# A change to a kernel

A Trainium2 kernel in raw Bass. Each change is traced through the code before it is run; then its result is given, and at the end why.

## The inputs

From the reference program:

~~~python
D_MODEL = 1024
BATCH = 1
SEQ = 512
DEPTH = 2
CHUNK = 64
N_EVEN = (DEPTH + 1) // 2
N_ODD = DEPTH // 2
GLA_HEADS = 4
GLA_DK = 64
GLA_DV = 128
GLA_GATE_RANK = 16
GLA_TAU = 16.0
SWA_Q_HEADS = 8
SWA_KV_HEADS = 2
SWA_HEAD_DIM = 64
SWA_WINDOW = 128
SWA_WINDOW_CHUNKS = SWA_WINDOW // CHUNK
ROPE_THETA = 10000.0
GDN_HEADS = 8
GDN_DK = 128
GDN_DV = 128
CONV_K = 4
CONV_CH = 2 * GDN_HEADS * GDN_DK + GDN_HEADS * GDN_DV
D_FF = ((8 * D_MODEL + 3 * 256 - 1) // (3 * 256)) * 256
ALPHA = (2 * DEPTH) ** 0.25
BETA_INIT = (8 * DEPTH) ** -0.25
LN_EPS = 1e-5
RMS_EPS = 1e-6
EVEN_WIDTHS = (GLA_HEADS * GLA_DK, GLA_HEADS * GLA_DK, GLA_HEADS * GLA_DV, GLA_GATE_RANK,
               GLA_HEADS * GLA_DV, SWA_Q_HEADS * SWA_HEAD_DIM, SWA_KV_HEADS * SWA_HEAD_DIM,
               SWA_KV_HEADS * SWA_HEAD_DIM)
EVEN_IN = sum(EVEN_WIDTHS)
EVEN_MIX = GLA_HEADS * GLA_DV + SWA_Q_HEADS * SWA_HEAD_DIM
ODD_WIDTHS = (CONV_CH, GDN_HEADS, GDN_HEADS, GDN_HEADS * GDN_DV)
def setup_inputs(seed: int = 0) -> dict:
    key = jax.random.key(seed)
    ks = jax.random.split(key, 24)
    f32 = jnp.float32
    nrm = lambda kk, shape, scale: jax.random.normal(kk, shape, f32) * scale
    dt0 = jnp.exp(jax.random.uniform(ks[10], (N_ODD, GDN_HEADS), f32, math.log(1e-3), math.log(1e-1)))
    return {
        'x': nrm(ks[0], (BATCH, SEQ, D_MODEL), 1.0),
        'ev_w_in': nrm(ks[1], (N_EVEN, D_MODEL, EVEN_IN), D_MODEL ** -0.5),
        'ev_gla_w_a2': nrm(ks[2], (N_EVEN, GLA_GATE_RANK, GLA_HEADS * GLA_DK), GLA_GATE_RANK ** -0.5),
        'ev_gla_b_a': nrm(ks[3], (N_EVEN, GLA_HEADS * GLA_DK), 0.1),
        'ev_gla_norm_g': 1.0 + nrm(ks[4], (N_EVEN, GLA_HEADS * GLA_DV), 0.02),
        'ev_swa_sinks': nrm(ks[5], (N_EVEN, SWA_Q_HEADS), 1.0),
        'ev_w_out': nrm(ks[6], (N_EVEN, EVEN_MIX, D_MODEL), BETA_INIT * EVEN_MIX ** -0.5),
        'od_w_in': nrm(ks[7], (N_ODD, D_MODEL, ODD_IN), D_MODEL ** -0.5),
        'od_conv_w': nrm(ks[8], (N_ODD, CONV_K, CONV_CH), CONV_K ** -0.5),
        'od_a_log': jnp.log(jax.random.uniform(ks[9], (N_ODD, GDN_HEADS), f32, 1.0, 16.0)),
        'od_dt_bias': dt0 + jnp.log(-jnp.expm1(-dt0)),
        'od_norm_g': 1.0 + nrm(ks[11], (N_ODD, GDN_DV), 0.02),
        'od_w_out': nrm(ks[12], (N_ODD, ODD_MIX, D_MODEL), BETA_INIT * ODD_MIX ** -0.5),
        'ffn_w_gate': nrm(ks[13], (DEPTH, D_MODEL, D_FF), D_MODEL ** -0.5),
        'ffn_w_up': nrm(ks[14], (DEPTH, D_MODEL, D_FF), D_MODEL ** -0.5),
        'ffn_w_down': nrm(ks[15], (DEPTH, D_FF, D_MODEL), BETA_INIT * D_FF ** -0.5),
        'ln1_g': 1.0 + nrm(ks[16], (DEPTH, D_MODEL), 0.02),
        'ln1_b': nrm(ks[17], (DEPTH, D_MODEL), 0.02),
        'ln2_g': 1.0 + nrm(ks[18], (DEPTH, D_MODEL), 0.02),
        'ln2_b': nrm(ks[19], (DEPTH, D_MODEL), 0.02),
    }
def setup_inputs(seed=0):
    import zlib
    import numpy as np
    out = dict(_drawn_inputs(seed))
    spreads = {}
    factors = {'ev_gla_w_a2': 3.332,
     'ev_gla_b_a': 8.0,
     'ev_gla_norm_g': 8.0,
     'ev_swa_sinks': 8.0,
     'od_norm_g': 67.017}
    for name, (base, spread) in spreads.items():
        noise = np.random.default_rng([zlib.crc32(name.encode()), seed]).standard_normal(out[name].shape)
        drawn = base * np.exp(spread * noise) if base else spread * noise
        out[name] = jnp.asarray(drawn.astype(out[name].dtype))
    for name, factor in factors.items():
        out[name] = (out[name] * factor).astype(out[name].dtype)
    return out
~~~

## The kernel

This version passes the check below. Parts that the changes do not touch are left out, as marked.

~~~python
from contextlib import ExitStack
import numpy as np
import concourse.bass as bass
from concourse import mybir
F32 = mybir.dt.float32
F32R = mybir.dt.float32r
I32 = mybir.dt.int32
ALU = mybir.AluOpType
ACT = mybir.ActivationFunctionType
AX = mybir.AxisListType.X
P = 128
D = 1024
SEQ = 512
NT = SEQ // P
KD = D // P
CH = 64
NC = SEQ // CH
DFF = ((8 * D + 3 * 256 - 1) // (3 * 256)) * 256
KF = DFF // P
# ... lines 20 to 22 left out
GH, GDK, GDV, GRANK, TAU = 4, 64, 128, 16, 16.0
QH, KVH, HD = 8, 2, 64
# ... lines 25 to 34 left out
SQ0 = GR0 + GH * GDV
# ... lines 36 to 39 left out
WCOLS = 2048
LEVELS = (1, 2, 4, 8, 16, 32, 64)
QK_AFTER = 2
def shape_constants():
# ... lines 44 to 57 left out
    keep = np.broadcast_to((np.arange(SEQ) % CH != 0).astype(np.float32), (P, SEQ))
    return {
        "c_eye": np.eye(P, dtype=np.float32),
        "c_upto": upto,
        "c_odd": np.ascontiguousarray(np.concatenate([(neg_t == 0.0).astype(np.float32), neg_t, pos_l, levels], 1)),
        "c_rope": np.ascontiguousarray(rope),
        "c_keep": np.ascontiguousarray(keep),
    }
def weight_plan(A):
    blocks = []
    def add(name, w, k0, nk, c0, width):
        view = w[k0 * P:(k0 + nk) * P, c0:c0 + width].rearrange("(k p) n -> p k n", p=P)
        blocks.append((name, k0, nk, width, view))
    def add_tm(name, w, kt, c0, width):
        k0 = 0
        while k0 < kt:
            nk = (kt - k0) % 4 or 4
            add(name, w, k0, nk, c0, width)
            k0 += nk
    ev, od = A["ev_w_in"][0], A["od_w_in"][0]
    def ffn(layer):
        g, u, d = (A[n][layer] for n in ("ffn_w_gate", "ffn_w_up", "ffn_w_down"))
        for f in range(0, KF, 2):
            add(("gate", layer, f), g, 0, KD, f * P, 256)
# ... lines 82 to 89 stand in the diff
    add_tm(("gv",), ev, KD, GV0, 512)
    add_tm(("gr",), ev, KD, GR0, 512)
    for half in range(2):
        add_tm(("mix", 0, half), A["ev_w_out"][0], KD, half * 512, 512)
    ffn(0)
    for part, c0 in ((1, OK0), (0, OQ0), (2, OV0)):
        for n in range(0, KD, 2):
            add(("conv", part * KD + n), od, 0, KD, c0 + n * P, 256)
    for half in range(2):
        add_tm(("og", half), od, KD, OG0 + half * 512, 512)
    for half in range(2):
        add_tm(("mix", 1, half), A["od_w_out"][0], KD, half * 512, 512)
    ffn(1)
    return blocks
# ... lines 104 to 109 left out
FILLED = set(FILLERS.values()) | set(TAIL_FILLERS[0]) | set(TAIL_FILLERS[1])
OG_ORDER = [FILLERS[k] for k in sorted(FILLERS) if FILLERS[k][0] == "og"]
def unit_plan():
    u = []
    tiles = range(NT)
    def ln(i):
        u.extend(("xT", i, k) for k in range(KD))
    def ffn(layer):
        for f in range(0, KF, 2):
# ... lines 119 to 126 stand in the diff
    u += [("a2", 0), ("a2", 1)] + [("gv", t) for t in tiles]
    for t in tiles:
        u += [("score", t, 0), ("score", t, 1), ("kd", t), ("gr", t), ("gattn", t), ("gstate", t, 0), ("gout", t),
# ... lines 130 to 133 left out
    u += [("mix", 0, half, t) for half in range(2) for t in tiles if ("mix", 0, half, t) not in FILLED]
    ln(1)
    ffn(0)
    ln(2)
    for i, n in enumerate(CONV_ORDER):
# ... lines 139 to 147 left out
    for t in tiles:
# ... lines 149 to 164 left out
    u += [("mix", 1, half, t) for half in range(2) for t in tiles if ("mix", 1, half, t) not in FILLED]
    ln(3)
    ffn(1)
    return {key: i for i, key in enumerate(u)}
def trunk_kernel(nc, A, out):
    blocks = weight_plan(A)
    NB = len(blocks)
    unit = unit_plan()
    first_block = {}
    for b, blk in enumerate(blocks):
        first_block.setdefault(blk[0], b)
    ctx = ExitStack()
    with ctx:
        base = (nc.sbuf_base + 63) // 64 * 64
        here = [base]
        def sb(name, shape, dt=F32, at=None):
            size = (int(np.prod(shape[1:])) * 4 + 31) // 32 * 32
            off = here[0] if at is None else at
            if at is None:
                here[0] += size
            assert off + size <= nc.sbuf_usable_end, (name, off + size)
            return nc.alloc_sbuf_tensor_at(name, shape, dt, offset=off)
        w_raw = sb("w_raw", [P, 2, WCOLS])
        w_hi = sb("w_hi", [P, 2, WCOLS], F32R)
# ... lines 189 to 195 stand in the diff
        convw = sb("convw", [P, CONV_K * 3 * KD])
        sinks = sb("sinks", [P, QH])
        a_log = sb("a_log", [P, GDN_H])
# ... lines 199 to 202 left out
        rstd = sb("rstd", [P, NT])
# ... lines 204 to 216 left out
        s_max = sb("s_max", [P, QH])
        s_snk = sb("s_snk", [P, QH])
        s_den = sb("s_den", [P, QH])
        g_mu = sb("g_mu", [P, GH])
        g_var = sb("g_var", [P, GH])
        ARENA = here[0]
        q_pad = sb("q_pad", [P, GH, SEQ])
        g_q = sb("g_q", [P, 2, SEQ])
        g_k = sb("g_k", [P, 2, SEQ])
        g_kd = sb("g_kd", [P, 2, SEQ])
# ... lines 227 to 233 stand in the diff
        g_norm = sb("g_norm", [P, GH * GDV])
        g_at = sb("g_at", [P, GH, P])
        g_kdt = sb("g_kdt", [P, 2, P])
# ... lines 237 to 239 left out
        r_tmp = sb("r_tmp", [P, 4, QH, RH])
        s_v = sb("s_v", [P, NT, KVH * HD])
        s_vsh = sb("s_vsh", [P, NT, KVH * HD])
        s_qT = sb("s_qT", [P, QH // 2, SEQ])
        s_kT = sb("s_kT", [P, 2 * KVH, CH + SEQ])
        q_rot_at = here[0]
        q_rot = sb("q_rot", [P, NT, QH * HD])
        k_pad = sb("k_pad", [P, NT, 2 * KVH, P])
        s_p = sb("s_p", [P, 2, 512], at=q_rot_at)
        s_pT = sb("s_pT", [P, 2, 512], at=q_rot_at + 4096)
        o_tm = sb("o_tm", [P, 2, D], at=q_rot_at + 8192)
        here[0] = ARENA
        h_hi = sb("h_hi", [P, KF, SEQ], F32R)
        h_lo = sb("h_lo", [P, KF, SEQ], F32R)
        ln_rows = sb("ln_rows", [P, 2, D])
        f_ab = sb("f_ab", [P, 4, SEQ])
        rows_at = ARENA + 2 * KF * SEQ * 4
        vec_rows = sb("vec_rows", [P, P], at=rows_at)
        conv_rows = sb("conv_rows", [P, P], at=rows_at + 512)
        here[0] = ARENA
        qkv = sb("qkv", [P, 3 * KD, SEQ])
        gate_s = sb("gate_s", [P, NT, D])
        o_upto = sb("o_upto", [P, P])
# ... lines 263 to 268 left out
        ba_raw = sb("ba_raw", [P, KD, P], at=here[0])
        ba_hi = sb("ba_hi", [P, KD, P], F32R, at=here[0] + KD * P * 4)
        ba_lo = sb("ba_lo", [P, KD, P], F32R, at=here[0] + 2 * KD * P * 4)
        ba_fm = sb("ba_fm", [BA, SEQ], at=here[0])
# ... lines 273 to 279 left out
        OO = sb("OO", [P, GDN_H, P])
        banks = [ctx.enter_context(nc.psum_tensor(f"bank{i}", [P, 512], F32)) for i in range(8)]
        def sem(name):
            return ctx.enter_context(nc.semaphore(name))
# ... lines 284 to 290 stand in the diff
        w_used = sem("w_used")
        consts = sem("consts")
        zeroed = sem("zeroed")
        def bank(key):
            return banks[unit[key] % 8]
        def full(e, key):
            if e is nc.vector or e is nc.scalar:
                e.drain()
            e.wait_ge(bank_full[unit[key] % 8], unit[key] // 8 + 1)
        def taken(e, key):
# ... lines 301 to 309 stand in the diff
        count = 0
        for b, (name, k0, nk, width, _) in enumerate(blocks):
            last = b + 1 == NB or blocks[b + 1][0] != name
# ... lines 313 to 318 left out
            else:
                key = {"skv": ("skv", NT - 1), "sq": ("sq", NT - 1), "gv": ("gv", NT - 1), "gr": ("gr", NT - 1),
                       "gq": ("gq", 1), "gk": ("gk", 1), "ga": ("ga",)}.get(name[0])
# ... lines 322 to 324 left out
                    key = ("conv", name[1] + 1)
                elif key is None:
# ... lines 327 to 333 stand in the diff
            "ba_landed", "ba_hi_ready", "ba_lo_ready", "ba_exp", "ba_mid", "g_ready", "dec_ready", "dec_exp", "conv_raw", "conv_silu",
            "conv_sq", "rn_ready", "gu_ready", "e_ready", "ga_arg", "gt_arg", "ga_exp", "gt_exp", "gate_ready", "eye_ready", "s0_ready", "o_sq",
# ... lines 336 to 350 left out
        tile_cols = [slice(t * P, (t + 1) * P) for t in range(NT)]
        hsl = [slice(0, Q4), slice(Q4, GDN_H)]
        N_CONST, N_CONST_ODD = 15, 4
        @block_.sync
        def _(sp):
# ... lines 356 to 369 stand in the diff
            small.append((vec_rows[64:66, :], A["ev_gla_b_a"].rearrange("l (k p) -> (l k) p", p=P)))
            small.append((conv_rows[0:96, :], A["od_conv_w"][0].rearrange("c (n p) -> (c n) p", p=P)))
            small.append((sinks[:, :], A["ev_swa_sinks"][0:1, :].broadcast_to([P, QH])))
            small.append((a_log[:, :], A["od_a_log"][0:1, :].broadcast_to([P, GDN_H])))
            small.append((dt_bias[:, :], A["od_dt_bias"][0:1, :].broadcast_to([P, GDN_H])))
            small.append((onorm_row[:, :], A["od_norm_g"][0:1, :].broadcast_to([P, P])))
            small.append((g_a2[:, :], A["ev_gla_w_a2"][0]))
            small.append((g_keep[:, :], A["c_keep"]))
            small.append((g_norm[:, :], A["ev_gla_norm_g"][0:1, :].broadcast_to([P, GH * GDV])))
            small.append((rope[:, :, :, :], A["c_rope"].rearrange("p (t c r) -> p t c r", t=NT, c=2)))
            for dst, src in small:
                sp.dma_start(dst, src).then_inc(consts, 16)
            assert len(small) == N_CONST
            def load_until(b):
                while at[0] < b:
                    load_block(at[0])
                    at[0] += 1
            def load_ln(i):
                g, v = (("ln1_g", "ln1_b"), ("ln2_g", "ln2_b"))[(i + 1) % 2]
                layer = (i - 1) // 2
                for j, nm in enumerate((g, v)):
# ... lines 391 to 396 stand in the diff
            load_until(first_block[("down", 0, 1)])
            sp.wait_ge(s["x_affine"], 2 * NT)
            load_ln(2)
            load_until(first_block[("gate", 1, 0)] + 1)
            taken(sp, ("oT", 1, NT - 1, 1))
            load_ln(3)
            load_until(first_block[("down", 1, 1)])
            sp.wait_ge(s["x_affine"], 6 * NT)
            load_ln(4)
            load_until(NB)
            for t in range(NT):
                sp.wait_ge(y_ready[t], 2)
                sp.dma_start(out[0, t * P:(t + 1) * P, :], x_tm[:, t, :]).then_inc(s["out_sent"], 16)
            sp.wait_ge(s["out_sent"], 16 * NT)
# ... lines 411 to 420 stand in the diff
                for k in range(1, KD, 2):
# ... lines 422 to 432 stand in the diff
            affine, turned = {}, {}
            for i, name in ((1, ("gate", 0, 0)), (2, ("conv", KD)), (3, ("gate", 1, 0))):
# ... lines 435 to 465 left out
            def delta_rule():
# ... lines 467 to 469 left out
                for t in range(NT):
                    for hg in range(2):
                        taken(pool, ("drow", t, hg))
                        pool.tensor_tensor(GT[:, hsl[hg], :], GU[:, hsl[hg], :],
                                           o_negt[:, :].unsqueeze(1).broadcast_to([P, 4, P]), ALU.add)\
# ... lines 475 to 485 left out
                    for name in (("og", 1), ("mix", 1, 0)):
                        if t == SPLIT_IN[name]:
                            split_lo(first_block[name])
                            split_lo(first_block[name] + 1)
# ... lines 490 to 496 stand in the diff
                if b == first_block[("gr",)] + 1:
                    for t in range(NT):
# ... lines 499 to 501 left out
                if b in turned:
                    low_parts(turned[b])
                    if turned[b] == 2:
                        pool.wait_ge(s["ba_hi_ready"], 1)
                        pool.tensor_tensor(ba_lo[:, :, :], ba_raw[:, :, :], ba_hi[:, :, :].bitcast(F32), ALU.subtract)\
                            .then_inc(s["ba_lo_ready"], 1)
                if b in affine:
                    i, t = affine[b]
                    n = 2 * (NT * (i - 1) + t)
                    full(pool, ("xT", i, KD - 1))
                    pool.wait_ge(s["ln_landed"], 32 * i)
                    pool.tensor_tensor(x_tm[:, t, :], x_tm[:, t, :], ln_rows[:, 0, :], ALU.mult)\
                        .then_inc(s["x_affine"], 1)
                    pool.wait_ge(s["x_affine"], n + 1)
                    pool.tensor_tensor(x_tm[:, t, :], x_tm[:, t, :], ln_rows[:, 1, :], ALU.add)\
# ... lines 517 to 519 left out
            pool.wait_ge(s["ln_landed"], 32 * 4)
            for t in range(NT // 2):
                pool.wait_ge(s["z_norm"], NT * 3 + t + 1)
                pool.tensor_tensor(x_tm[:, t, :], x_tm[:, t, :], ln_rows[:, 0, :], ALU.mult).then_inc(y_ready[t], 1)
                pool.wait_ge(y_ready[t], 1)
                pool.tensor_tensor(x_tm[:, t, :], x_tm[:, t, :], ln_rows[:, 1, :], ALU.add).then_inc(y_ready[t], 1)
        @block_.scalar
        def _(act):
            steps = [0]
            split = [0]
            def link(ins):
                steps[0] += 1
                ins.then_inc(s["act_step"], 1)
                act.wait_ge(s["act_step"], steps[0])
# ... lines 534 to 551 stand in the diff
                for t in range(NT):
                    act.wait_ge(s["ln_var"], NT * (i - 1) + t + 1)
                    act.activation(rstd[:, t:t + 1], mv[:, t, 1:2], ACT.Sqrt, bias=eps[:, 0:1])\
                       .then_inc(s["ln_stat"], 1)
            def round_o(layer, t):
                for i in range(2):
                    full(act, ("oT", layer, t, i))
                    act.activation(x_hi[:, 4 * i:4 * i + 4, tile_cols[t]], fm4(("oT", layer, t, i)),
                                   ACT.Copy).then_inc(s["o_hi_ready"], 1)
            def ffn(layer):
                for f in range(0, KF, 2):
                    b = first_block[("gate", layer, f)]
                    split_to(b + 1)
                    for j in range(2):
# ... lines 566 to 568 left out
                        take(act.activation(f_ab[:, j, :], bank(("gate", layer, f + j))[:, :], ACT.Silu),
                             ("gate", layer, f + j))
                    split_to(b + 2)
                    for j in range(2):
                        taken(act, ("up", layer, f + j))
                        act.activation(h_hi[:, f + j, :], f_ab[:, 2 + j, :], ACT.Copy).then_inc(s["h_hi_ready"], 1)
# ... lines 575 to 588 stand in the diff
            split_to(first_block[("gk",)])
            for n in range(2):
                full(act, ("gq", n))
                take(act.activation(g_q[:, n, :], bank(("gq", n))[:, :], ACT.Copy, scale=GDK ** -0.5), ("gq", n))
            split_to(first_block[("ga",)])
            for n in range(2):
                full(act, ("gk", n))
                take(act.activation(g_k[:, n, :], bank(("gk", n))[:, :], ACT.Copy), ("gk", n))
            split_to(first_block[("gv",)])
            full(act, ("ga",))
            take(act.activation(g_ga[:, :], bank(("ga",))[0:GRANK, :], ACT.Copy), ("ga",))
            split_to(first_block[("gv",)] + 1)
            for t in range(NT):
                full(act, ("qT", t))
                take(act.activation(s_qT[:, :, tile_cols[t]], fm4(("qT", t)), ACT.Copy), ("qT", t))
                full(act, ("kT", t))
                take(act.activation(s_kT[:, :, CH + t * P:CH + (t + 1) * P], fm4(("kT", t)), ACT.Copy), ("kT", t))
            act.wait_ge(s["a2_mid"], 2)
            link(act.activation(g_e[:, :, :], g_kd[:, :, :], ACT.Exp))
# ... lines 608 to 654 left out
            for dst, c0, n in ((o_upto, 0, P), (o_negt, P, P), (o_posl, 2 * P, P)):
                act.dma_start(dst[:, :], A["c_odd"][:, c0:c0 + n]).then_inc(consts, 16)
# ... lines 657 to 660 left out
            act.activation(ba_hi[:, :, :], ba_raw[:, :, :], ACT.Copy).then_inc(s["ba_hi_ready"], 1)
# ... lines 662 to 749 left out
            split_to(NB - 1)
            layer_norm(4)
        @block_.vector
        def _(dve):
            steps = [0]
            def link(ins):
                steps[0] += 1
                ins.then_inc(s["dve_step"], 1)
                dve.wait_ge(s["dve_step"], steps[0])
            def k4(key):
                return bank(key)[:, :].rearrange("p (k n) -> p k n", k=4)
# ... lines 761 to 764 left out
            def round_x(i):
                gcol = 32 * ((i + 1) % 2) + 8 * ((i - 1) // 2)
                def low(k):
                    dve.wait_ge(s["x_hi_ready"], KD * i + k + 1)
                    dve.tensor_tensor(x_lo[:, k, :], f_ab[:, k % 4, :], x_hi[:, k, :].bitcast(F32), ALU.subtract)\
                       .then_inc(s[("x_lo_even", "x_lo_odd")[k % 2]], 1)
                for k in range(KD):
                    full(dve, ("xT", i, k))
# ... lines 773 to 787 stand in the diff
                    cols = x_hi[:, 4 * i:4 * i + 4, tile_cols[t]].bitcast(F32)
                    take(dve.tensor_tensor(x_lo[:, 4 * i:4 * i + 4, tile_cols[t]], k4(("oT", layer, t, i)), cols,
                                           ALU.subtract), ("oT", layer, t, i))
            def layer_norm(i, group, layer):
                def normalise(t):
                    dve.wait_ge(s["ln_stat"], NT * (i - 1) + t + 1)
                    link(dve.reciprocal(rstd[:, t:t + 1], rstd[:, t:t + 1]))
                    if i == 4 and t >= NT // 2:
                        dve.wait_ge(s["ln_landed"], 32 * 4)
                        dve.scalar_tensor_tensor(x_tm[:, t, :], x_tm[:, t, :], mv[:, t, 0:1], ln_rows[:, 0, :],
                                                 ALU.subtract, ALU.mult).then_inc(y_ready[t], 1)
                        dve.wait_ge(y_ready[t], 1)
                        dve.scalar_tensor_tensor(x_tm[:, t, :], x_tm[:, t, :], rstd[:, t:t + 1], ln_rows[:, 1, :],
                                                 ALU.mult, ALU.add).then_inc(y_ready[t], 1)
                        return
                    dve.tensor_scalar(x_tm[:, t, :], x_tm[:, t, :], mv[:, t, 0:1], rstd[:, t:t + 1],
                                      ALU.subtract, ALU.mult).then_inc(s["z_norm"], 1)
                for half in range(2):
                    for t in range(NT):
                        if (group, layer, half, t) not in FILLED:
                            add_sublayer(i, group, layer, half, t)
                        if half:
                            dve.wait_ge(s["half_stats"], 2 * NT * (i - 1) + NT + t + 1)
                            dve.bn_aggr(mv[:, t, :], stats[:, t, :, :].rearrange("p a b -> p (a b)"))\
                               .then_inc(s["ln_var"], 1)
                            if t:
                                normalise(t - 1)
                normalise(NT - 1)
            def add_sublayer(i, group, layer, half, t):
# ... lines 817 to 822 stand in the diff
                taken(dve, key)
                dve.bn_stats(stats[:, t, half, :], cols).then_inc(s["half_stats"], 1)
            def ffn(layer):
                for f in range(KF):
                    n = layer * KF + f
                    taken(dve, ("gate", layer, f))
                    full(dve, ("up", layer, f))
                    take(dve.tensor_tensor(f_ab[:, 2 + f % 2, :], bank(("up", layer, f))[:, :], f_ab[:, f % 2, :],
                                           ALU.mult), ("up", layer, f))
# ... lines 832 to 840 stand in the diff
            def rotate(src, dst, t, heads):
                cos = over_heads(rope[:, t, 0, :], heads)
                sin = over_heads(rope[:, t, 1, :], heads)
                a, b, c, d = (r_tmp[:, i, 0:heads, :] for i in range(4))
                dve.tensor_tensor(a, src[:, :, 0:RH], cos, ALU.mult)
                dve.tensor_tensor(b, src[:, :, RH:HD], sin, ALU.mult)
                dve.tensor_tensor(c, src[:, :, RH:HD], cos, ALU.mult)
                link(dve.tensor_tensor(d, src[:, :, 0:RH], sin, ALU.mult))
# ... lines 849 to 854 stand in the diff
                last = rotate(src, even[:, :, 0, 0:HD], t, KVH)
                take(last, ("skv", t))
                taken(dve, ("skv", t))
                dve.tensor_copy(even[:, :, 1, HD:P], even[:, :, 0, 0:HD]).then_inc(s["k_rotated"], 1)
# ... lines 859 to 868 stand in the diff
                     ("a2", n))
                taken(dve, ("a2", n))
# ... lines 871 to 873 left out
            link(dve.scalar_tensor_tensor(g_kd[:, :, :], g_B[:, :, :], 0.0, g_e[:, :, :], ALU.min, ALU.subtract))
            for n in range(2):
                dve.tensor_tensor_scan(g_B[:, n, :], g_keep[:, :], g_kd[:, n, :], 0.0, ALU.mult, ALU.add)\
# ... lines 877 to 879 left out
            for n in range(2):
                bv = g_B[:, n, :].rearrange("p (c l) -> p c l", l=CH)
                ins = dve.tensor_tensor(s_p[:, n, :].rearrange("p (c l) -> p c l", l=CH),
                                        bv[:, :, CH - 1:CH].broadcast_to([P, NC, CH]), bv, ALU.subtract)
            ins.then_inc(s["g_gate"], 1)
            dve.wait_ge(s["g_exp"], 1)
            taken(dve, ("gq", 1))
            for e in range(2):
                rows = slice(e * GDK, (e + 1) * GDK)
# ... lines 889 to 897 left out
            for t in range(NT):
# ... lines 899 to 940 left out
                sq = r_tmp[:, 0:2, :, :].rearrange("p a b c -> p (a b c)")
                link(dve.tensor_tensor(sq, o_tm[:, t % 2, 0:512], o_tm[:, t % 2, 0:512], ALU.mult))
                dve.tensor_reduce(g_var[:, :], heads4(sq), AX, ALU.add).then_inc(s["o_var"], 1)
# ... lines 944 to 967 left out
            for i, n in enumerate(CONV_ORDER):
# ... lines 969 to 971 left out
                for back in range(1, CONV_K):
                    tap = (CONV_K - 1 - back) * 3 * KD + n
                    dst = conv_acc(i)[:, back:]
# ... lines 975 to 1019 left out
            def out_square_sum(t):
                for hg in range(2):
                    dve.wait_ge(s["o_sq"], 2 * t + hg + 1)
                    dve.tensor_reduce(oms[:, hsl[hg]], M1[:, hsl[hg], :], AX, ALU.add).then_inc(s["ov_ready"], 1)
# ... lines 1024 to 1028 left out
            for t in range(NT):
# ... lines 1030 to 1118 left out
                for hg in H if t < NT - 1 else ():
                    key = ("kv", t, hg)
                    full(dve, key)
                    for h in range(4 * hg, 4 * hg + 4):
                        ins = dve.scalar_tensor_tensor(ST[:, h, :], ST[:, h, :], edl[:, h:h + 1],
                                                       k4(key)[:, h % 4, :], ALU.mult, ALU.add)
# ... lines 1125 to 1132 left out
            round_x(3)
# ... lines 1134 to 1136 left out
        def _(pe):
            def fill(key):
# ... lines 1139 to 1141 left out
                return bank(key)
            def done(ins, key):
                ins.then_inc(bank_full[unit[key] % 8], 1)
            def mm3(out_ap, st, mv_, start, stop):
                pe.matmul(out_ap, st[0], mv_[0], start=start, stop=False)
# ... lines 1147 to 1155 stand in the diff
                return tuple(w[:, b % 2, at_:at_ + width] for w in (w_hi, w_lo))
            def xcols(k, cols):
                return x_hi[:, k, cols], x_lo[:, k, cols]
            def hcols(k, cols):
                return h_hi[:, k, cols], h_lo[:, k, cols]
            ALL = slice(0, SEQ)
            def fm_block(b, keys, fresh=None, width=P):
# ... lines 1163 to 1165 left out
                for n, k in steps:
                    if n == 0:
                        weights_there(b, k)
                    if fresh is not None and n == 0:
                        low_part_there(pe, fresh, k)
                    ps = fill(keys[n]) if k == 0 else bank(keys[n])
# ... lines 1172 to 1174 left out
            def tm_group(name, wait_k, src=xcols, kt=KD, in_turn=False, tiles=range(NT)):
                b = first_block[name]
                while b < NB and blocks[b][0] == name:
                    _, k0, nk, width, _v = blocks[b]
                    steps = [(kk, t) for kk in range(nk) for t in tiles]
                    if in_turn and k0 + nk == kt:
                        steps = [(kk, t) for t in tiles for kk in range(nk)]
                    waited = -1
                    for kk, t in steps:
                        if kk > waited:
                            weights_there(b, kk)
                            wait_k(k0 + kk)
                            waited = kk
                        key = (*name, t)
                        ps = fill(key) if k0 + kk == 0 else bank(key)
                        ins = mm3(ps[:, 0:width], src(k0 + kk, tile_cols[t]), weights(b, kk, 0, width),
                                  k0 + kk == 0, k0 + kk == kt - 1)
                        if k0 + kk == kt - 1:
                            done(ins, key)
                    if k0 + nk < kt:
                        ins.then_inc(w_used, 1)
                    b += 1
            def no_wait(k):
# ... lines 1198 to 1208 left out
                done(ins, key)
            def filler(t, place):
                if (t, place) in FILLERS:
# ... lines 1212 to 1221 stand in the diff
                        if t == NT - 1:
                            done(ins, ("xT", i, k))
            def turn_o(layer, t):
                for i in range(2):
# ... lines 1226 to 1231 left out
                    for j in range(4):
                        k = 4 * i + j
                        src = o_tm[:, t % 2, k * P:(k + 1) * P] if layer == 0 else OO[:, k, :]
                        ins = pe.transpose(ps[:, j * P:(j + 1) * P], src, eye[:, :])
                    done(ins, ("oT", layer, t, i))
            def mix_and_norm(layer):
                def have(k):
                    taken(pe, ("oT", layer, NT - 1, k // 4))
                for half in range(2):
                    tiles = [t for t in range(NT) if ("mix", layer, half, t) not in FILLED]
                    tm_group(("mix", layer, half), have, in_turn=half == 1, tiles=tiles)
                turn_x(2 * layer + 1)
            def ffn(layer):
                for f in range(0, KF, 2):
                    fresh = 2 * layer + 1 if f == 0 else None
                    b = first_block[("gate", layer, f)]
                    fm_block(b, [("gate", layer, f), ("gate", layer, f + 1)], fresh)
                    fm_block(b + 1, [("up", layer, f), ("up", layer, f + 1)])
                def have(k):
# ... lines 1251 to 1264 stand in the diff
            for t in range(NT):
                ps = fill(("qT", t))
                taken(pe, ("sq", t))
                for j in range(4):
                    ins = pe.transpose(ps[:, j * P:(j + 1) * P], q_rot[:, t, j * P:(j + 1) * P], eye[:, :])
# ... lines 1270 to 1272 left out
                for j in range(4):
                    ins = pe.transpose(ps[:, j * P:(j + 1) * P], k_pad[:, t, j, :], eye[:, :])
# ... lines 1275 to 1279 left out
            tm_group(("gv",), no_wait)
# ... lines 1281 to 1405 left out
            for t in range(NT):
# ... lines 1407 to 1479 left out
                for hg in H:
                    taken(pe, ("ws", t, hg))
                    taken(pe, ("qk", t, hg))
                    ps = bank(("o", t, hg))
# ... lines 1484 to 1499 left out
def kernel(**inputs):
    import concourse.bacc as bacc
    from concourse.bass_utils import run_bass_kernel_spmd
    nc = bacc.Bacc("TRN2", target_bir_lowering=False, num_devices=1)
# ... lines 1504 to 1509 stand in the diff
    out = nc.dram_tensor("out_dram", (1, SEQ, D), F32, kind="ExternalOutput").ap()
    trunk_kernel(nc, views, out)
    r = run_bass_kernel_spmd(nc, [arrays], core_ids=[0])
    return r.results[0]["out_dram"]
~~~

## The check

Each version is built for the chip and then run in the instruction-level simulator with its race detector on. The run must end, and the outputs must be finite and agree with the reference within bounds. A version can fail by a data race, a semaphore race, a deadlock, NaN or inf, wrong values, a read of memory that it has not written, or a refusal by the build. The simulator fills memory that was never written with NaN and refuses most reads of bytes that still belong to an earlier tile.

## Change 1, to the kernel above

~~~diff
--- before.py
+++ after.py
@@ -82,8 +82,8 @@
             add(("up", layer, f), u, 0, KD, f * P, 256)
         for half in range(2):
             add_tm(("down", layer, half), d, KF, half * 512, 512)
+    add_tm(("sq",), ev, KD, SQ0, 512)
     add(("skv",), ev, 0, KD, SKV0, 2 * KVH * HD)
-    add_tm(("sq",), ev, KD, SQ0, 512)
     add(("gq",), ev, 0, KD, GQ0, 256)
     add(("gk",), ev, 0, KD, GK0, 256)
     add(("ga",), ev, 0, KD, GA0, P)
@@ -119,8 +119,7 @@
             u.extend([("gate", layer, f), ("gate", layer, f + 1), ("up", layer, f), ("up", layer, f + 1)])
         for half in range(2):
             u.extend(("down", layer, half, t) for t in tiles)
-    ln(0)
-    u += [("skv", t) for t in tiles] + [("const", 0), ("const", 1)] + [("sq", t) for t in tiles]
+    u += [("sq", t) for t in tiles] + [("skv", t) for t in tiles] + [("const", 0), ("const", 1)]
     u += [("gq", 0), ("gq", 1), ("gk", 0), ("gk", 1), ("ga",)]
     for t in tiles:
         u += [("qT", t), ("kT", t)]
@@ -189,7 +188,9 @@
         w_lo = sb("w_lo", [P, 2, WCOLS], F32R)
         x_hi = sb("x_hi", [P, KD, SEQ], F32R)
         x_lo = sb("x_lo", [P, KD, SEQ], F32R)
+        x_at = here[0]
         x_tm = sb("x_tm", [P, NT, D])
+        x_fm = sb("x_fm", [P, KD, SEQ], at=x_at)
         eye = sb("eye", [P, P])
         small0 = here[0]
         lnc = sb("lnc", [P, 66])
@@ -227,7 +228,9 @@
         g_B = sb("g_B", [P, 2, SEQ])
         g_e = sb("g_e", [P, 2, SEQ])
         g_v = sb("g_v", [P, NT, GH * GDV])
+        g_r_at = here[0]
         g_r = sb("g_r", [P, NT, GH * GDV])
+        warm = sb("warm", [P, SEQ], F32R, at=g_r_at)
         g_ga = sb("g_ga", [GRANK, SEQ])
         g_a2 = sb("g_a2", [GRANK, GH * GDK])
         g_keep = sb("g_keep", [P, SEQ])
@@ -284,7 +287,8 @@
         bank_full = [sem(f"bank_full{i}") for i in range(8)]
         bank_taken = [sem(f"bank_taken{i}") for i in range(8)]
         w_landed = [sem(f"w_landed{i}") for i in range(2)]
-        x_landed = [sem(f"x_landed{t}") for t in range(NT)]
+        x_fm_landed = [sem(f"x_fm_landed{k}") for k in range(KD)]
+        w_first = [sem(f"w_first{k}") for k in range(4)]
         y_ready = [sem(f"y_ready{t}") for t in range(NT)]
         w_hi_ready = sem("w_hi_ready")
         w_lo_ready = sem("w_lo_ready")
@@ -301,9 +305,14 @@
             e.wait_ge(bank_taken[unit[key] % 8], unit[key] // 8 + 1)
         def take(ins, key):
             ins.then_inc(bank_taken[unit[key] % 8], 1)
-        def half_cols(b, half):
+        def pieces(b):
             _, _, nk, width, _v = blocks[b]
-            return slice(0, nk // 2 * width) if half == 0 else slice(nk // 2 * width, nk * width)
+            n = nk if b == 0 else 2
+            return [slice(i * nk // n * width, (i + 1) * nk // n * width) for i in range(n)]
+        def split_count(b, i):
+            return i + 1 if b == 0 else 2 * b + 2 + i + 1
+        def split_all(b):
+            return split_count(b, len(pieces(b)) - 1)
         def low_part_there(e, i, k):
             e.wait_ge(s[("x_lo_even", "x_lo_odd")[k % 2]], KD // 2 * i + k // 2 + 1)
         block_end = []
@@ -327,7 +336,7 @@
                     key = (*name, NT - 1)
                 block_end.append((bank_full[unit[key] % 8], unit[key] // 8 + 1))
         s = {n: sem(n) for n in (
-            "eye_landed", "ln_landed", "x_hi_ready", "x_lo_even", "x_lo_odd", "z_norm", "half_stats", "ln_stat", "ln_var",
+            "eye_landed", "x_landed", "ln_landed", "warm_ready", "x_hi_ready", "x_lo_even", "x_lo_odd", "z_norm", "half_stats", "ln_stat", "ln_var",
             "x_affine", "out_sent", "act_step", "dve_step", "o_hi_ready", "h_hi_ready", "h_lo_ready",
             "sv_copied", "sv_shifted", "k_rotated", "a2_exp", "a2_mid", "g_scan", "g_exp", "g_gate",
             "k_decayed", "q_gated", "k_gated", "s_shift", "s_prob", "o_var", "o_rstd", "o_even", "gr_ready",
@@ -356,14 +365,14 @@
             def load_block(b):
                 name, k0, nk, width, view = blocks[b]
                 if b >= 2:
-                    sp.wait_ge(w_lo_ready, 2 * (b - 1))
+                    sp.wait_ge(w_lo_ready, split_all(b - 2))
                 dst = w_raw[:, b % 2, 0:nk * width].rearrange("p (k n) -> p k n", k=nk)
                 sp.dma_start(dst, view).then_inc(w_landed[b % 2], 16)
-            load_block(0)
+            for k in range(KD):
+                sp.dma_start(x_fm[:, k, :], A["x_fm"][k * P:(k + 1) * P, :]).then_inc(x_fm_landed[k], 16)
+                if k == 4:
+                    load_block(1)
             sp.dma_start(eye[:, :], A["c_eye"]).then_inc(s["eye_landed"], 16)
-            for t in range(NT):
-                sp.dma_start(x_tm[:, t, :], A["x"][0, t * P:(t + 1) * P, :]).then_inc(x_landed[t], 16)
-            load_block(1)
             small = [(upto[:, :], A["c_upto"])]
             for i, nm in enumerate(("ln1_g", "ln1_b", "ln2_g", "ln2_b")):
                 small.append((vec_rows[16 * i:16 * i + 16, :], A[nm].rearrange("l (k p) -> (l k) p", p=P)))
@@ -391,6 +400,10 @@
                     sp.dma_start(ln_rows[:, j, :], A[nm][layer:layer + 1, :].broadcast_to([P, D]))\
                       .then_inc(s["ln_landed"], 16)
             at = [2]
+            load_until(first_block[("gk",)])
+            low_part_there(sp, 0, KD - 2)
+            low_part_there(sp, 0, KD - 1)
+            sp.dma_start(x_tm[:, :, :], A["x"][0].rearrange("(t p) d -> p t d", p=P)).then_inc(s["x_landed"], 16)
             load_until(first_block[("gate", 0, 0)] + 1)
             taken(sp, ("oT", 0, NT - 1, 1))
             load_ln(1)
@@ -411,10 +424,8 @@
         @block_.gpsimd
         def _(pool):
             def split_lo(b):
-                name, k0, nk, width, _v = blocks[b]
-                for half in range(2):
-                    c = half_cols(b, half)
-                    pool.wait_ge(w_hi_ready, 2 * b + half + 1)
+                for i, c in enumerate(pieces(b)):
+                    pool.wait_ge(w_hi_ready, split_count(b, i))
                     pool.tensor_tensor(w_lo[:, b % 2, c], w_raw[:, b % 2, c], w_hi[:, b % 2, c].bitcast(F32),
                                        ALU.subtract).then_inc(w_lo_ready, 1)
             def low_parts(i):
@@ -422,11 +433,13 @@
                     pool.wait_ge(s["x_hi_ready"], KD * i + k + 1)
                     pool.tensor_tensor(x_lo[:, k, :], f_ab[:, k % 4, :], x_hi[:, k, :].bitcast(F32), ALU.subtract)\
                         .then_inc(s["x_lo_odd"], 1)
+            split_lo(0)
+            split_lo(1)
+            pool.memset(s_vsh[:, :, :], 0.0).then_inc(zeroed, 1)
+            pool.memset(s_kT[:, :, 0:CH], 0.0).then_inc(zeroed, 1)
             pool.memset(q_pad[:, :, :], 0.0).then_inc(zeroed, 1)
             pool.memset(g_at[:, :, :], 0.0).then_inc(zeroed, 1)
             pool.memset(g_S[:, :, :, :], 0.0).then_inc(zeroed, 1)
-            pool.memset(s_kT[:, :, 0:CH], 0.0).then_inc(zeroed, 1)
-            pool.memset(s_vsh[:, :, :], 0.0).then_inc(zeroed, 1)
             pool.memset(ones[:, :], 1.0).then_inc(zeroed, 1)
             pool.memset(eps[:, 0:1], LN_EPS).then_inc(zeroed, 1)
             pool.memset(eps[:, 1:2], RMS_EPS).then_inc(zeroed, 1)
@@ -490,7 +503,7 @@
                     if t + 1 < NT:
                         prepare(t + 1)
                 gate_output(NT - 1)
-            for b in range(NB):
+            for b in range(2, NB):
                 if first_block[("og", 1)] <= b < first_block[("mix", 1, 1)]:
                     continue
                 split_lo(b)
@@ -534,18 +547,15 @@
             def split_to(b):
                 while split[0] <= min(b, NB - 1):
                     i = split[0]
-                    act.wait_ge(w_landed[i % 2], 16 * (i // 2 + 1))
+                    act.wait_ge(w_landed[i % 2], 16 * (i // 2 + i % 2))
                     if i >= 2:
                         act.wait_ge(*block_end[i - 2])
-                        act.wait_ge(w_lo_ready, 2 * (i - 1))
-                    for half in range(2):
-                        c = half_cols(i, half)
+                        act.wait_ge(w_lo_ready, split_all(i - 2))
+                    for c in pieces(i):
                         act.activation(w_hi[:, i % 2, c], w_raw[:, i % 2, c], ACT.Copy).then_inc(w_hi_ready, 1)
                     split[0] += 1
             def round_x(i):
                 for k in range(KD):
-                    if i == 0 and k == 3:
-                        split_to(first_block[("sq",)])
                     taken(act, ("xT", i, k))
                     act.activation(x_hi[:, k, :], f_ab[:, k % 4, :], ACT.Copy).then_inc(s["x_hi_ready"], 1)
             def layer_norm(i):
@@ -575,14 +585,29 @@
                     split_to(b + 3)
             def fm4(key):
                 return bank(key)[:, :].rearrange("p (k n) -> p k n", k=4)
+            _, _, nk, width, view = blocks[0]
+            for kk, c in enumerate(pieces(0)):
+                act.dma_start(w_raw[:, 0, c], view[:, kk, :]).then_inc(w_first[kk], 16)
+            act.wait_ge(s["warm_ready"], 1)
+            act.activation(warm[:, 0:1], warm[:, 0:1].bitcast(F32), ACT.Copy)
+            def round_first(k):
+                act.wait_ge(x_fm_landed[k], 16)
+                act.activation(x_hi[:, k, :], x_fm[:, k, :], ACT.Copy).then_inc(s["x_hi_ready"], 1)
+            for kk, c in enumerate(pieces(0)):
+                act.wait_ge(w_first[kk], 16)
+                act.activation(w_hi[:, 0, c], w_raw[:, 0, c], ACT.Copy).then_inc(w_hi_ready, 1)
+                round_first(kk)
+            split[0] = 1
+            round_first(4)
+            split_to(1)
+            for k in range(5, KD):
+                round_first(k)
+            split_to(first_block[("gq",)])
             act.wait_ge(zeroed, 8)
-            split_to(0)
-            round_x(0)
             for t in range(NT):
                 full(act, ("skv", t))
                 act.activation(s_v[:, t, :], bank(("skv", t))[:, KVH * HD:2 * KVH * HD], ACT.Copy)\
                    .then_inc(s["sv_copied"], 1)
-            split_to(first_block[("sq",)] + 1)
             act.wait_ge(s["sv_copied"], NT)
             act.dma_start(s_vsh[CH:P, :, :], s_v[0:CH, :, :]).then_inc(s["sv_shifted"], 16)
             act.dma_start(s_vsh[0:CH, 1:NT, :], s_v[CH:P, 0:NT - 1, :]).then_inc(s["sv_shifted"], 16)
@@ -773,15 +798,10 @@
                     if k >= 4:
                         low_part_there(dve, i, k - 4)
                     src = bank(("xT", i, k))[:, :]
-                    if i == 0:
-                        take(dve.tensor_copy(f_ab[:, k % 4, :], src), ("xT", i, k))
-                    else:
-                        take(dve.tensor_scalar(f_ab[:, k % 4, :], src, lnc[:, gcol + k:gcol + k + 1],
-                                               lnc[:, gcol + 16 + k:gcol + 17 + k], ALU.mult, ALU.add), ("xT", i, k))
-                    if k and (k % 2 or i == 0):
+                    take(dve.tensor_scalar(f_ab[:, k % 4, :], src, lnc[:, gcol + k:gcol + k + 1],
+                                           lnc[:, gcol + 16 + k:gcol + 17 + k], ALU.mult, ALU.add), ("xT", i, k))
+                    if k % 2:
                         low(k - 1)
-                if i == 0:
-                    low(KD - 1)
             def round_o(layer, t):
                 for i in range(2):
                     dve.wait_ge(s["o_hi_ready"], 2 * (NT * layer + t) + i + 1)
@@ -817,6 +837,8 @@
                 key = (group, layer, half, t)
                 if i > 1:
                     dve.wait_ge(s["x_affine"], 2 * NT * (i - 2) + 2 * (t + 1))
+                else:
+                    dve.wait_ge(s["x_landed"], 16)
                 full(dve, key)
                 cols = x_tm[:, t, half * 512:(half + 1) * 512]
                 take(dve.scalar_tensor_tensor(cols, cols, ALPHA, bank(key)[:, :], ALU.mult, ALU.add), key)
@@ -832,9 +854,11 @@
                     dve.wait_ge(s["h_hi_ready"], n + 1)
                     dve.tensor_tensor(h_lo[:, f, :], f_ab[:, 2 + f % 2, :], h_hi[:, f, :].bitcast(F32), ALU.subtract)\
                        .then_inc(s["h_lo_ready"], 1)
-            round_x(0)
-            low_part_there(dve, 0, KD - 2)
-            low_part_there(dve, 0, KD - 1)
+            dve.memset(warm[:, :].bitcast(F32), 0.0).then_inc(s["warm_ready"], 1)
+            for k in range(KD):
+                dve.wait_ge(s["x_hi_ready"], k + 1)
+                dve.tensor_tensor(x_lo[:, k, :], x_fm[:, k, :], x_hi[:, k, :].bitcast(F32), ALU.subtract)\
+                   .then_inc(s[("x_lo_even", "x_lo_odd")[k % 2]], 1)
             dve.memset(k_pad[:, :, :, :].rearrange("p a b c -> p (a b c)"), 0.0).then_inc(zeroed, 1)
             dve.wait_ge(zeroed, 9)
             dve.wait_ge(consts, 16 * N_CONST)
@@ -849,6 +873,10 @@
                 dve.tensor_tensor(dst[:, :, 0:RH], a, b, ALU.subtract)
                 return dve.tensor_tensor(dst[:, :, RH:HD], c, d, ALU.add)
             for t in range(NT):
+                full(dve, ("sq", t))
+                dst = q_rot[:, t, :].rearrange("p (h d) -> p h d", h=QH)
+                take(rotate(bank(("sq", t))[:, :].rearrange("p (h d) -> p h d", h=QH), dst, t, QH), ("sq", t))
+            for t in range(NT):
                 dve.wait_ge(s["sv_copied"], t + 1)
                 even = k_pad[:, t, :, :].rearrange("p (g e) c -> p g e c", e=2)
                 src = bank(("skv", t))[:, 0:KVH * HD].rearrange("p (h d) -> p h d", h=KVH)
@@ -859,10 +887,6 @@
             for i, (dst, n) in enumerate(((lnc, 66), (convw, 96))):
                 full(dve, ("const", i))
                 take(dve.tensor_copy(dst[:, 0:n], bank(("const", i))[:, 0:n]), ("const", i))
-            for t in range(NT):
-                full(dve, ("sq", t))
-                dst = q_rot[:, t, :].rearrange("p (h d) -> p h d", h=QH)
-                take(rotate(bank(("sq", t))[:, :].rearrange("p (h d) -> p h d", h=QH), dst, t, QH), ("sq", t))
             for n in range(2):
                 full(dve, ("a2", n))
                 take(dve.tensor_scalar(g_B[:, n, :], bank(("a2", n))[:, :], lnc[:, 64 + n:65 + n], None, ALU.add),
@@ -1147,9 +1171,9 @@
                 pe.matmul(out_ap, st[0], mv_[1], start=False, stop=False)
                 return pe.matmul(out_ap, st[1], mv_[0], start=False, stop=stop)
             def weights_there(b, kk):
-                nk = blocks[b][2]
-                if kk in (0, nk // 2):
-                    pe.wait_ge(w_lo_ready, 2 * b + (1 if kk == 0 else 2))
+                nk, n = blocks[b][2], len(pieces(b))
+                if kk % (nk // n) == 0:
+                    pe.wait_ge(w_lo_ready, split_count(b, kk // (nk // n)))
             def weights(b, kk, c0, width):
                 n = blocks[b][3]
                 at_ = kk * n + c0
@@ -1212,10 +1236,7 @@
                     tile_of(FILLERS[t, place])
             def turn_x(i):
                 for t in range(NT):
-                    if i == 0:
-                        pe.wait_ge(x_landed[t], 16)
-                    else:
-                        pe.wait_ge(s["z_norm"], NT * (i - 1) + t + 1)
+                    pe.wait_ge(s["z_norm"], NT * (i - 1) + t + 1)
                     for k in range(KD):
                         ps = fill(("xT", i, k)) if t == 0 else bank(("xT", i, k))
                         ins = pe.transpose(ps[:, tile_cols[t]], x_tm[:, t, k * P:(k + 1) * P], eye[:, :])
@@ -1251,14 +1272,16 @@
                     pe.wait_ge(s["h_lo_ready"], layer * KF + k + 1)
                 for half in range(2):
                     tm_group(("down", layer, half), have, hcols, KF, in_turn=half == 1)
+            pe.wait_ge(s["warm_ready"], 1)
+            for _ in range(8):
+                pe.matmul(bank(("skv", NT - 1))[:, :], warm[:, 0:P], warm[:, :], start=True, stop=True)
+            tm_group(("sq",), lambda k: low_part_there(pe, 0, k))
+            tm_group(("skv",), no_wait)
             pe.wait_ge(s["eye_landed"], 16)
-            turn_x(0)
-            tm_group(("skv",), lambda k: low_part_there(pe, 0, k))
             pe.wait_ge(consts, 16 * N_CONST)
             for i, (src, n) in enumerate(((vec_rows, 66), (conv_rows, 96))):
                 ps = fill(("const", i))
                 done(pe.transpose(ps[:, 0:n], src[0:n, :], eye[0:n, 0:n]), ("const", i))
-            tm_group(("sq",), no_wait)
             fm_block(first_block[("gq",)], [("gq", 0), ("gq", 1)])
             fm_block(first_block[("gk",)], [("gk", 0), ("gk", 1)])
             fm_block(first_block[("ga",)], [("ga",)])
@@ -1504,6 +1527,7 @@
     arrays, views = {}, {}
     given = {n: np.ascontiguousarray(inputs[n]) for n in _INS}
     given.update(shape_constants())
+    given["x_fm"] = np.ascontiguousarray(given["x"][0].T)
     for name, a in given.items():
         arrays[name + "_dram"] = a
         views[name] = nc.dram_tensor(name + "_dram", a.shape, mybir.dt.from_np(a.dtype), kind="ExternalInput").ap()
~~~

### Trace

1. The hunks, in order.
- weight_plan: `sq` takes blocks 0 and 1, `skv` block 2, `gq` 3, `gk` 4, `ga` 5.
- unit_plan: `ln(0)` is dropped. The order becomes sq, skv, const.
- SBUF: `x_fm` aliases `x_tm`, and `warm` aliases the first 2048 bytes of `g_r`.
- Semaphores: `x_fm_landed[8]`, `w_first[4]`, `x_landed` and `warm_ready`.
- `pieces`, `split_count` and `split_all` replace the half arithmetic.
- SP: eight x_fm loads, block 1, then later one x_tm load.
- Pool: `split_lo(0)` and `split_lo(1)` come first, and the loop starts at 2.
- ACT: loads block 0, touches `warm`, rounds x directly.
- DVE: `round_x` loses its case 0. It memsets `warm`, makes x_lo from x_fm, and rotates sq before skv and const.
- PE: eight warm matmuls, sq, skv, then const.
- Host: x transposed.

2. Block and piece counts. sq has nk=4 and width 512, so 2048 columns per block. `n = nk if b == 0 else 2` gives block 0 four 512-column pieces. `split_count` gives 1..4 for block 0, 5,6 for block 1 and 7,8 for block 2. So `split_all(0)` is 4 and `split_all(1)` is 6. Pool and ACT increment in the same order. In `weights_there`, block 0 tests every kk; block 1 tests kk=0 and 2, needing 5 and 6; block 2 (nk=8) tests kk=0 and 4, needing 7 and 8. These agree.

3. Does the landed count follow block 0 leaving SP? `load_block` never runs for 0. Slot 0 therefore first increments for block 2, and `16 * (i // 2 + i % 2)` asks 16 for i=2, 32 for i=4, 16 for i=1 and 32 for i=3. Block 0 has one `w_first[kk]` per piece, each with its own wait. Closed by those waits.

4. Does reloading raw slot 0 wait for its readers? Block 2 waits `w_lo_ready` 4. Each low part follows the matching high part through `w_hi_ready`, so both readers are finished. w_hi slot 0 waits additionally on `block_end[0]`; the lines that set it for a non-final block are left out, but `tm_group` increments `w_used` after that block.

5. Units. sq is 0..3, skv 4..7, const 8 and 9 (banks 0 and 1), gq 10 and 11, gk 12 and 13, ga 14. Formerly ga was 22. Every later unit moves by exactly 8, so the banks remain and the wait values follow from `unit[key] // 8`. The warm matmuls write bank 7, the bank of `("skv", 3)`, which only PE writes before its group starts with start=True. Matmuls complete in program order according to the Trainium skill's page "TensorE: Matmul & The Clock Gate". No reader takes the dummy result.

6. x_fm against x_tm. Both are 16384 bytes. ACT reads x_fm[k] after its landing; DVE waits `x_hi_ready` k+1, subtracts, and increments even or odd. Even reaches 4 at k=6 and odd 4 at k=7. SP waits on both before the x_tm load, which covers DVE's reads and ACT's reads before them. `add_sublayer` for i=1 waits `x_landed` 16. Later calls want `KD // 2 * i`, matching four of each from x's first pass. The alias is ordered.

7. Can the start deadlock? ACT needs warm_ready, then the landings. Pool's first split needs ACT's first high piece. Then the memsets give zeroed 8 and DVE's k_pad gives 9. ACT's split of block 3 needs `("sq", 3)` full and w_lo_ready 6, neither of which needs ACT's later copies. SP loads 2 and 3 before waiting on x_lo. PE's const fill needs sq 0 and 1 taken, and DVE gets there after consts. No cycle appears.

8. Is `warm` ordered between its users? DVE: `dve.memset(warm[:, :].bitcast(F32), 0.0).then_inc(s["warm_ready"], 1)`. PE: `pe.wait_ge(s["warm_ready"], 1)` and eight matmuls reading `warm[:, 0:P]` and `warm[:, :]`. ACT: the same wait, then `act.activation(warm[:, 0:1], warm[:, 0:1].bitcast(F32), ACT.Copy)`. ACT's write of column 0 overlaps both PE operands. The activation has no increment, and PE waits for nothing from ACT before the matmuls. The reverse direction also lacks an edge: before this write ACT waits only for DVE. PE's later w_lo_ready waits come after the warm reads, so they order nothing here. Both engines are released by one increment. The value is 0 either way, but a read and a write of the same 4 bytes per partition remain unordered. This is a data race on every schedule.

9. Are the consts' rows intact now that q_rot is written earlier? DFF is 2816 and KF 22, so `rows_at` is ARENA+90112, with both row buffers ending at 91136. Printed buffers up to g_kdt sum to 55296. Lines 237 to 239 are left out; call their bytes h. The flattened r_tmp slice must have 512 elements, so RH is 32 and r_tmp 4096 bytes. Then s_v 2048, s_vsh 2048, s_qT 8192 and s_kT 9216 put q_rot at 80896+h to 89088+h, and k_pad after it to 97280+h.

10. The earlier code memsets k_pad before its consts wait, so a passing version cannot have rows inside k_pad: h is at least 2048. For h below 10240 the rows lie in q_rot. Formerly DVE took the const transposes before rotating sq. Now it waits only `full(dve, ("sq", t))` and writes q_rot, while PE reads `vec_rows` and `conv_rows` after the whole skv group. No wait joins these for the later tiles: PE's const fills need only sq 0 and 1 taken, and full of sq precedes the transposes. This would be a second race and could also spoil lnc and convw. Its certainty depends on h, which is not printed.

11. Remaining places. The x DMA rearrangement has partitions in dim 0 on the SBUF side. `x_fm` from the host has shape 1024 by 512, matching each 128-row load. ACT's in-place copy and DVE's memset are SBUF to SBUF, which both engines may access. The F32 memset seen by a float32r matmul is a possible builder matter; the Trainium skill does not say.

12. Weighing. Counting, slots, banks and the x alias hold. The `warm[:, 0:1]` write beside PE's reads is the earliest fault and independent of schedule. The q_rot overlap, probable from the byte sums, falls in the same class. The forecast is that the race detector stops the run at the warm-up buffer. The main doubt is a build refusal over the unrounded operand.

Verdict before the run: it fails with a data race (chance of passing: 6 in 100).

### Result

The version failed with a data race.

~~~text
RaceCondition: Single-core race (core 0)
WRITE(warm_91) without proper synchronization with prior op READ(warm_91) which is PE instruction #8, but this WRITE is only synchronized with PE instructions through #0.
Prior Instruction I-4666 :  PE Matmult out=[dt.float32@bank7_set:[[512, 128], [1, 512]]] in=[dt.float32r@warm_91_set:[[512, 128], [1, 512]], dt.float32r@warm_91_set:[[512, 128], [1, 128]]] start_tensor_calc=True stop_tensor_calc=True tile_size=(128, 128) tile_position=(0, 0) 
Current Instruction I-1025 : ACT Activation wait:S[warm_ready]>=1 out=[dt.float32r@warm_91_set:[[512, 128], [1, 1]]] in=[dt.float32@warm_91_set:[[512, 128], [1, 1]], 0, 1, 0] func=ActivationFunctionType.Copy 
~~~

## Trying a fix

Step 8 found it: ACT's I-1025 writes `warm` column 0 beside PE's read I-4666. ACT needs a column PE never reads. Steps 9 and 10's likely rows overlap needs separate space. Also, `act.wait_ge(zeroed, 8)` can count DVE's now-earlier `k_pad` increment; 9 counts every memset.

~~~diff
--- before.py
+++ after.py
@@ -231,5 +231,5 @@
         g_r_at = here[0]
         g_r = sb("g_r", [P, NT, GH * GDV])
-        warm = sb("warm", [P, SEQ], F32R, at=g_r_at)
+        warm = sb("warm", [P, SEQ + 1], F32R, at=g_r_at)
         g_ga = sb("g_ga", [GRANK, SEQ])
         g_a2 = sb("g_a2", [GRANK, GH * GDK])
@@ -249,4 +249,5 @@
         q_rot = sb("q_rot", [P, NT, QH * HD])
         k_pad = sb("k_pad", [P, NT, 2 * KVH, P])
+        rows_at = here[0]
         s_p = sb("s_p", [P, 2, 512], at=q_rot_at)
         s_pT = sb("s_pT", [P, 2, 512], at=q_rot_at + 4096)
@@ -257,5 +258,4 @@
         ln_rows = sb("ln_rows", [P, 2, D])
         f_ab = sb("f_ab", [P, 4, SEQ])
-        rows_at = ARENA + 2 * KF * SEQ * 4
         vec_rows = sb("vec_rows", [P, P], at=rows_at)
         conv_rows = sb("conv_rows", [P, P], at=rows_at + 512)
@@ -590,5 +590,5 @@
                 act.dma_start(w_raw[:, 0, c], view[:, kk, :]).then_inc(w_first[kk], 16)
             act.wait_ge(s["warm_ready"], 1)
-            act.activation(warm[:, 0:1], warm[:, 0:1].bitcast(F32), ACT.Copy)
+            act.activation(warm[:, SEQ:SEQ + 1], warm[:, SEQ:SEQ + 1].bitcast(F32), ACT.Copy)
             def round_first(k):
                 act.wait_ge(x_fm_landed[k], 16)
@@ -604,5 +604,5 @@
                 round_first(k)
             split_to(first_block[("gq",)])
-            act.wait_ge(zeroed, 8)
+            act.wait_ge(zeroed, 9)
             for t in range(NT):
                 full(act, ("skv", t))
@@ -1275,5 +1275,5 @@
             pe.wait_ge(s["warm_ready"], 1)
             for _ in range(8):
-                pe.matmul(bank(("skv", NT - 1))[:, :], warm[:, 0:P], warm[:, :], start=True, stop=True)
+                pe.matmul(bank(("skv", NT - 1))[:, :], warm[:, 0:P], warm[:, 0:SEQ], start=True, stop=True)
             tm_group(("sq",), lambda k: low_part_there(pe, 0, k))
             tm_group(("skv",), no_wait)
~~~

PE reads `warm` columns 0 to 511 and ACT touches only column 512, inside `g_r`. The rows move 1024 bytes past `k_pad`, so the early `q_rot` writes miss them. The wait for 9 counts all eight Pool memsets and DVE's one, and DVE reaches its memset without ACT's later work, so no cycle arises. The risks are a space limit or an early user of the moved rows in left-out lines; both look small. Chance of passing: 82 in 100.

The patched version failed with a data race.

~~~text
RaceCondition: Single-core race (core 0)
WRITE(r_tmp_101) without proper synchronization with prior op READ(r_tmp_101) which is DVE instruction #33, but this WRITE is only synchronized with DVE instructions through #32.
Prior Instruction I-2676 : DVE TensorTensor wait:S[dve_step]>=4 out=[dt.float32@q_rot_106_set+1536:[[2048, 128], [64, 8], [1, 32]]] in=[dt.float32@r_tmp_101_set:[[1024, 128], [1, 256]], dt.float32@r_tmp_101_set+256:[[1024, 128], [1, 256]]] op=AluOpType.subtract 
Current Instruction I-2679 : DVE TensorTensor wait:S[sv_copied]>=1 out=[dt.float32@r_tmp_101_set:[[1024, 128], [1, 64]]] in=[dt.float32@bank4_set:[[512, 128], [64, 2], [1, 32]], dt.float32@rope_100_set:[[256, 128], [0, 2], [1, 32]]] op=AluOpType.mult 
~~~

### A second try, on top of the first

The `warm` race is gone, so that repair was right but fell short: another fault that it hid now shows. I-2676 is the subtract in `rotate` for `sq`, reading `r_tmp` and writing `q_rot`; I-2679 is the first multiply for `("skv", 0)`, overwriting `r_tmp`. The write is synchronized with DVE instructions through #32, the read is #33. Between two `sq` tiles `full` drains DVE, and between two `skv` tiles `taken` waits for the last add. Change 1 put the `sq` loop directly before the `skv` loop, whose first step only waits for `sv_copied`, an ACT signal. DVE must wait for its own last rotation: the increment of `take(..., ("sq", t))` sits on the final add, so one `taken` for `("sq", NT - 1)` after the loop supplies the edge. The next loop, over `const`, starts with `full` and needs nothing.

~~~diff
--- before.py
+++ after.py
@@ -877,4 +877,5 @@
                 dst = q_rot[:, t, :].rearrange("p (h d) -> p h d", h=QH)
                 take(rotate(bank(("sq", t))[:, :].rearrange("p (h d) -> p h d", h=QH), dst, t, QH), ("sq", t))
+            taken(dve, ("sq", NT - 1))
             for t in range(NT):
                 dve.wait_ge(s["sv_copied"], t + 1)
~~~

The added wait asks bank 3 for one taken increment, which the last `sq` rotation posts itself, so it cannot deadlock. It orders the last reads of `r_tmp` before the first `skv` multiply, in the way that the `skv` loop already uses between its tiles. The run already passed the start and the `sq` rotations. What remains open is a later fault around the moved rows or the `x_tm` alias, which seems unlikely. Chance of passing: 84 in 100.

The patched version passed the check.

The last run confirms that the wait on `("sq", NT - 1)` cures the `r_tmp` race; the patched version was not run on a chip. All parts of change 1 stay. The row move guesses at left-out lines, and no run tested it or the `zeroed` count alone. "9 counts every memset" is false: the `warm` memset posts `warm_ready`. "1024 bytes past `k_pad`" is the rows' size; they start at its end. ACT now waits for `k_pad`; DVE's own semaphore could spare that.

## Why change 1 failed

Two rules decide the case. Engines are ordered only through semaphores, as the Trainium skill's architecture page says, and each message asks that a write be synchronized with a prior read of its bytes. The second run shows that on DVE a wait or an explicit drain is needed within the one engine too: program order on DVE did not satisfy the check for a write after a read.

Before the change no `warm` existed, and the `sq` rotations came last, followed by a `full` with its drain.

On a chip the pair at `warm` would do no harm by the code: the copy writes 0 over 0, and the dummy results have no reader before the `skv` group starts afresh with start=True. The checker alone objects to it.

The trace in hindsight. The forecast was right, and step 8 decided it. Step 12's claim that the counting holds is too wide: step 7 counted `zeroed` to 9 but missed that DVE's increment is ordered neither after ACT's wait for 8 nor after Pool's eight increments. That fault is read from the code; no run reported it.

The first run settles step 11's refusal doubt: the version was built and ran. Steps 9 and 10 rest on the left-out size h. Their sums recount, and the overlap with `q_rot` is likely, though no run reported it.

Step 9 gives the size of `r_tmp`, but no step checked the order of its uses. Step 1 lists the new order of the rotations, and the scratch buffer between the two loops was the place to look; the run of the first try found that race.

To carry over. When a warm-up or dummy instruction is added, check its output operand as well as its inputs: a dummy write with no semaphore edge to another engine's read of the same bytes is a race for the check, even if the value does not change. When work is moved earlier, recheck aliased scratch, scratch that two neighbouring loops of one engine share, and semaphores shared by two engines.
